# A change to a kernel

A Trainium2 kernel in raw Bass. Each change is traced through the code before it is run; then its result is given, and at the end why.

## The inputs

From the reference program:

~~~python
D_MODEL = 1024
BATCH = 1
SEQ = 256
DEPTH = 2
RET_WIDTH = D_MODEL // 2
RET_HEAD_DIM = 64
RET_HEADS = RET_WIDTH // RET_HEAD_DIM
DIFF_WIDTH = D_MODEL - RET_WIDTH
DIFF_HEAD_DIM = 64
DIFF_V_DIM = 2 * DIFF_HEAD_DIM
DIFF_HEADS = DIFF_WIDTH // DIFF_V_DIM
MIX_WIDTH = RET_WIDTH + DIFF_WIDTH
D_IN_PROJ = 4 * RET_WIDTH + 3 * DIFF_WIDTH
D_FF = -(-8 * D_MODEL // (3 * 256)) * 256
CHUNK = 128
Q_BLOCK = 128
EPS = 1e-6
CHUNK_2 = 64
HEAD_DIM = 64
NORM_EPS = 1e-6
A_HEADS = 4
A_W = A_HEADS * HEAD_DIM
A_LEFT_CHUNKS = 8
A_MAX_REL = 128
B_HEADS = 4
B_Q_LORA = 256
B_KV_LORA = 128
B_NOPE = 64
B_ROPE = 32
B_V = 64
ROPE_THETA = 10000.0
C_HEADS = 4
C_W = C_HEADS * HEAD_DIM
FORGET_BIAS_MEAN = 3.0
CONV_CH = 256
CONV_K = 31
N_BRANCH = 4
BRANCH_W = 256
D_FF_2 = 4 * D_MODEL
IN_SPLITS = (A_W, A_W, A_W,
             B_Q_LORA, B_KV_LORA, B_ROPE,
             C_W, C_W, C_W, C_HEADS,
             CONV_CH, CONV_CH)
IN_COLS = sum(IN_SPLITS)
_drawn_inputs = setup_inputs
def setup_inputs(seed=0):
    out = dict(first_inputs(seed))
    for name, value in second_inputs(seed + 1).items():
        if name != "x":
            out[name + "_2"] = value
    return out
def setup_inputs(seed=0):
    import zlib
    import numpy as np
    out = dict(_drawn_inputs(seed))
    spreads = {}
    factors = {'ret_norm_g': 4.038,
     'dq_norm_g': 3.789,
     'dk_norm_g': 3.652,
     'diff_norm_g': 3.439,
     'b_gate_2': 8.0,
     'rel_bias_2': 4.692,
     'g_q_lat_2': 8.0,
     'g_kv_lat_2': 7.835,
     'b_dw_2': 4.753,
     'g_conv_ln_2': 3.383,
     'b_conv_ln_2': 8.0}
    for name, (base, spread) in spreads.items():
        noise = np.random.default_rng([zlib.crc32(name.encode()), seed]).standard_normal(out[name].shape)
        drawn = base * np.exp(spread * noise) if base else spread * noise
        out[name] = __import__('jax').numpy.asarray(drawn.astype(out[name].dtype))
    for name, factor in factors.items():
        out[name] = (out[name] * factor).astype(out[name].dtype)
    return out
~~~

## The kernel

This version passes the check below. Parts that the changes do not touch are left out, as marked.

~~~python
from contextlib import ExitStack
import numpy as np
import concourse.bass as bass
from concourse import mybir
F32 = mybir.dt.float32
F32R = mybir.dt.float32r
I32 = mybir.dt.int32
ALU = mybir.AluOpType
ACT = mybir.ActivationFunctionType
AX = mybir.AxisListType
P = 128
SEQ = 256
R = SEQ // P
D = 1024
KT = D // P
DEPTH = 2
EPS = 1e-6
NB = 512
RING = 4
AHEAD = 3
LINE = 512
RETW, HD = 512, 64
# ... lines 23 to 27 left out
HALF = NB // 2
# ... lines 29 to 57 left out
C_ID, C_TRI, C_ANTI, C_DF, C_DB, C_DA = 0, 128, 256, 384, 896, 1408
C_MCH, C_MCA, C_INV, C_NEG, C_LI, C_OML, C_ONE = 1920, 2304, 2688, 2704, 2736, 2738, 2740
C_W = 2740 + 128
C_UP, C_LOW = C_DF, C_DF + SEQ
G_Q, G_K, G_D, G_R, G_W = 72, 74, 76, 78, 80
def shape_constants():
    c = np.zeros((P, C_W), np.float32)
# ... lines 65 to 75 left out
        c[:, C_DA + s * SEQ:C_DA + (s + 1) * SEQ] = np.abs(ahead - s * P)
    for at, unit in ((C_MCH, 64), (C_MCA, 1)):
        k = np.arange(P)
        c[:, at:at + P] = np.where(k[None, :] // unit <= p[:, None] // unit, 0.0, MASKED)
        q = P + p
        c[:, at + P:at + P + SEQ] = np.where(t[None, :] // unit <= q[:, None] // unit, 0.0, MASKED)
    c[:, C_INV:C_INV + 16] = 1.0 / (np.float32(10000.0) ** (np.arange(16, dtype=np.float32) / np.float32(16)))
    c[:, C_NEG:C_NEG + 32] = -0.5
    for l in range(DEPTH):
        li = 0.8 - 0.6 * np.exp(-0.3 * l)
        c[:, C_LI + l] = li
        c[:, C_OML + l] = 1.0 - li
    c[:, C_ONE:C_ONE + P] = 1.0
    return c
S_X, S_XM, S_XR = 0, 4, 6
S_Q, S_QR = 8, 40
S_NM, S_RS, S_RC = 72, 80, 88
S_O, S_OR, S_P, S_PR = 96, 112, 128, 136
S_L, S_LR = 144, 148
S_Z, S_M, S_A, S_LF = 152, 160, 168, 176
S_NM2, S_RS2, S_RC2 = 184, 188, 212
S_BN, S_MV, S_VR, S_X2 = 236, 248, 252, 254
# ... lines 98 to 104 stand in the diff
class Place:
    def __init__(self, e):
        self.e, self.base, self.k = e, {}, {}
    def now(self, name):
        return self.base.get(name, 0) + self.k.get(name, 0)
    def next(self, name, n=1):
        self.k[name] = self.k.get(name, 0) + n
        return self.now(name)
    def index(self, name):
        return self.k.get(name, 0)
    def rounds(self, n, per):
        base, k = dict(self.base), dict(self.k)
        with self.e.Fori(0, n) as i:
            for name, by in per.items():
                self.base[name] = i * by + base.get(name, 0)
            yield i
            grown = {x: self.k[x] - k.get(x, 0) for x in self.k if self.k[x] != k.get(x, 0)}
            assert grown == {x: y for x, y in per.items() if y}, (self.e, grown, per)
        self.base = base
        self.k = {x: k.get(x, 0) + n * per.get(x, 0) for x in {*k, *per}}
def bcast(row, at, n):
    return bass.AP(row.tensor, at, [[0, P], [1, n]])
def build(nc, t, out):
    with ExitStack() as ctx:
# ... lines 129 to 140 left out
        x = sb("x", [P, R, D])
        hT = sb("hT", [P, 2, KT, SEQ], F32R)
        hT_hi, hT_lo = hT[:, 0], hT[:, 1]
        cst = sb("cst", [P, C_W])
        small = sb("small", [P, B_W])
        gcols = sb("gcols", [P, G_W])
        ccols = sb("ccols", [P, DEPTH * 65])
        rope = sb("rope", [P, 2, R, 16])
        stat = sb("stat", [P, 256])
        lam = sb("lam", [P, 8])
# ... lines 151 to 162 left out
        sq1 = proj1[:, :, RV:RV + D]
# ... lines 164 to 170 left out
        mixed1 = over("mixed1", [P, R, D], 60)
# ... lines 172 to 185 left out
        mix2 = over("mix2", [P, R, D], 19.5)
# ... lines 187 to 202 left out
        convrow = cst[:, C_DF:C_DF + 768].rearrange("p (n c) -> p n c", n=3)
        ropetmp = cst[:, C_DF + 768:C_DF + 1024].rearrange("p (n c) -> p n c", n=4)
# ... lines 205 to 208 left out
        grows = over("grows", [G_W, P], 0)
        crows = over("crows", [P, DEPTH, P], 1)
        lrows = over("lrows", [P, 4, DEPTH * HD], 3)
        lprod = over("lprod", [P, 2, DEPTH * HD], 5)
        pos_i = over("pos_i", [P, R], 7, I32)
        ropet = over("ropet", [P, 6, R, 16], 8)
        gfin = over("gfin", [P, D], 64)
        outrow = over("outrow", [P, R, D], 32)
        ident = cst[:, C_ID:C_ID + P]
        junk = sb("junk", [P, NB])
        sum2.append(junk[:, :].rearrange("p (n t) -> p n t", n=2))
        bank = [ctx.enter_context(nc.psum_tensor(f"bank{i}", [P, NB], F32)) for i in range(8)]
        acc, turn, score = [bank[0:2], bank[2:4]], bank[4:6], bank[6:8]
        ident_in = sem("ident_in")
        consts_in = sem("consts_in")
        gains_in = sem("gains_in")
        small_in = sem("small_in")
        x_in = sem("x_in")
        x_rest_in = sem("x_rest_in")
# ... lines 228 to 234 left out
        turn_free = sem("turn_free")
# ... lines 236 to 246 left out
        act_done = sem("act_done")
# ... lines 248 to 252 left out
        act_job = sem("act_job")
# ... lines 254 to 274 left out
        def _(sp):
            q = Place(sp)
            sp.dma_start(ident, t["consts"][:, C_ID:C_ID + P]).then_inc(ident_in, 16)
            sp.dma_start(x[:, :, 0:NB], t["x"].rearrange("b (r p) d -> p (b r) d", p=P)[:, :, 0:NB]).then_inc(x_in, 16)
            def slab(*parts):
# ... lines 280 to 282 left out
                for dst, src in parts:
                    s = (q.index("slab") - 1) % RING
                    sp.dma_start(dst(w_raw[:, s]), src).then_inc(slab_in[s], 16)
            def rows(w, k0, n, c0, cols):
                def part(a, b):
                    src = w[(k0 + a) * P:(k0 + b) * P, bass.ds(c0, cols)]
                    return lambda s: s[:, a:b, 0:cols], src.rearrange("(c p) n -> p c n", p=P)
                if n == 1:
                    h = cols // 2
                    src = w[k0 * P:(k0 + 1) * P, :]
                    return [(lambda s: s[:, 0, 0:h], src[:, c0:c0 + h]),
                            (lambda s: s[:, 0, h:cols], src[:, c0 + h:c0 + cols])]
                return [part(0, n // 2), part(n // 2, n)]
            def halves(w, k0, c0):
                src = w[k0 * P:(k0 + 4) * P, bass.ds(c0, HALF)]
                return src.rearrange("(c p) n -> p c n", p=P)
            for l in q.rounds(DEPTH, dict(slab=len(KTS1))):
# ... lines 300 to 320 left out
            for l in q.rounds(DEPTH, dict(slab=len(KTS2))):
# ... lines 322 to 327 left out
                for n, (c0, cols) in enumerate(COLS2[2:], 2):
                    if n == 4:
                        sp.dma_start(hankel[:, :, :], bass.AP(
                            t["rel_ext"].tensor, l * (4 * 384), [[1, P], [384, 4], [1, SEQ]])).then_inc(layer_in, 16)
                        for row, name in enumerate(("b_dw_2", "g_conv_ln_2", "b_conv_ln_2")):
                            sp.dma_start(convrow[:, row, :], bcast(t[name], l * 256, 256)).then_inc(layer_in, 16)
                    for k0 in (0, 4):
                        slab(*rows(w["w_in"], k0, 4, c0, cols))
                for name in PRODUCTS:
# ... lines 337 to 340 left out
                    else:
                        n, b = ORDER[int(name[1]) // 2], int(name[1]) % 2
                        if name[0] == "G":
                            for k0 in (0, 4):
                                slab(*rows(w["w_gate"], k0, 4, n * D + b * NB, NB))
# ... lines 346 to 350 left out
                for i in q.rounds(UPS // 4, dict(slab=4)):
                    for b in range(4):
                        src = w["w_up"][:, bass.ds(i * (2 * NB) + b * HALF, HALF)].rearrange("(c p) n -> p c n", p=P)
                        slab((lambda s: narrow(s)[:, 0:4, :], src[:, 0:4, :]),
                             (lambda s: narrow(s)[:, 4:8, :], src[:, 4:8, :]))
# ... lines 356 to 358 left out
            for s in range(AHEAD):
                sp.wait_ge(lo_ready, q.next("slab"))
                sp.sem_inc(slab_in[s], 32)
            sp.wait_ge(acc_free, 2 + DEPTH * BLOCKS1 + DEPTH * BLOCKS2 - 2)
            sp.dma_start(gfin[:, :], bcast(t["g_final_2"], 0, D)).then_inc(x_in, 16)
# ... lines 364 to 367 left out
        def _(pe):
            q = Place(pe)
            pe.sem_inc(slab_used, RING)
            pe.wait_ge(ident_in, 16)
# ... lines 372 to 404 left out
            def turn_group(pieces, skip=0):
                pe.wait_ge(turn_free, q.next("turn"))
                b = turn[(q.index("turn") - 1) % 2]
                for src, col in pieces:
                    n, m = src.shape[0], src.shape[1]
                    tr = pe.transpose(b[0:m, col:col + n], src, ident[0:n, 0:n])
# ... lines 411 to 414 left out
                pe.wait_ge(turn_free, q.now("turn") + 2)
            def turn_model(src, groups, skip=0):
                for g in groups:
                    turn_group([(src[:, r, kt * P:(kt + 1) * P], (kt % 2) * SEQ + r * P)
                                for kt in (2 * g, 2 * g + 1) for r in range(R)], skip if g == groups[-1] else 0)
            def turn_x(b, skip=0):
                turn_model(x, (2 * b, 2 * b + 1), skip)
            def turn_added(skip=0):
                read_out(q.now("blk") - 1)
                turn_x(0, skip)
            def first_block(product, cols=NB):
                all_turned()
                a, last = open_block(), q.now("blk") - 1
                def turn_rest():
                    read_out(last)
                    turn_x(1)
                product(a, hT_hi, hT_lo, range(0, 4), cols, True, False, turn_rest)
                all_turned()
                product(a, hT_hi, hT_lo, range(4, 8), cols, False, True)
            def first_pair(product):
                all_turned()
                last, a = q.now("blk"), [open_block()]
                def turn_rest():
                    read_out(last)
                    turn_x(1)
                product(a[0], hT_hi, hT_lo, range(0, 4), NB, True, False, turn_rest)
                a.append(open_block())
                product(a[1], hT_hi, hT_lo, range(0, 4), NB, True, False)
                all_turned()
                for b in range(2):
                    product(a[b], hT_hi, hT_lo, range(4, 8), NB, False, True)
            def turn_pair(qsrc, ksrc):
                return turn_group([(qsrc(0), 0), (qsrc(1), P), (ksrc(0), 2 * P), (ksrc(1), 3 * P)])
# ... lines 448 to 460 stand in the diff
                def diff_scores(h):
                    for m in range(2):
                        b = score_bank()
                        pe.wait_ge(turn_free, group["diff", h] + 2)
                        for r in range(R):
                            mm = pe.matmul(b[:, r * SEQ:(r + 1) * SEQ], qkT1[64 * m:64 * m + 64, h, rows_of(r)],
                                           qkT1[64 * m:64 * m + 64, h, SEQ:2 * SEQ], start=True, stop=True)
                        mm.then_inc(scores, 1)
                def turn_combined(h):
                    pe.wait_ge(dve_ready, q.next("dve"))
                    group["comb", h] = turn_group([(comb1[:, h % 2, r, kt * P:(kt + 1) * P], kt * SEQ + r * P)
                                                   for kt in range(R) for r in range(R)])
                def diff_values(h):
                    pe.wait_ge(turn_free, group["comb", h] + 2)
                    if h == 0:
                        read_out(projection[3])
                    pe.wait_ge(turn_free, q.next("turn"))
                    o = turn[(q.index("turn") - 1) % 2]
                    for r in range(R):
                        for kt in range(R):
                            mm = pe.matmul(o[:, r * P:(r + 1) * P], combT1[:, h % 2, kt, rows_of(r)],
# ... lines 482 to 595 left out
                for _i in q.rounds(5, dict(slab=4, blk=2, turn=2)):
                    for _ in range(2):
# ... lines 598 to 613 left out
            pe.wait_ge(consts_in, 16)
            q.next("probs", DEPTH * DH)
            for l in q.rounds(DEPTH, dict(slab=len(KTS2), blk=BLOCKS2, turn=TURNS2, scores=12, pool=2, dve=6, hid=UPS,
# ... lines 617 to 684 left out
                def side():
# ... lines 686 to 690 left out
                    for g in range(2):
                        pe.wait_ge(turn_free, q.next("turn"))
                        for h in (2 * g, 2 * g + 1):
                            mm = pe.matmul(turn[(q.index("turn") - 1) % 2][:, (h % 2) * SEQ:(h % 2 + 1) * SEQ],
                                           cst[:, C_ANTI:C_ANTI + P], hankel[:, h, :], start=True, stop=True)
# ... lines 696 to 705 left out
                    tri, ones = cst[:, C_TRI:C_TRI + P], cst[:, C_ONE:C_ONE + P]
# ... lines 707 to 731 left out
                def product(*args):
                    slab_product(*args)
                    for _ in range(PLAN2.get(next(slabs), 0)):
# ... lines 735 to 784 left out
                read_out(last)
                turn_x(1)
                first.append((open_block(), up_slab()))
                hidden(*first[1], range(0, 4))
                for g in range(2):
                    pe.wait_ge(turn_free, q.now("turn") + 1 + g)
                    for opened in first:
                        hidden(*opened, range(4 + 2 * g, 6 + 2 * g))
                for _ in range(2):
                    hidden_block()
                for _i in q.rounds(UPS // 4 - 1, dict(slab=4, blk=4)):
                    for _ in range(4):
                        hidden_block()
                for b in range(2):
                    a = open_block()
                    for n in range(8):
                        if b == 0:
                            pe.wait_ge(hid_lo, q.next("hid", 2))
                        slab_product(a, hid2T_hi, hid2T_lo, range(4 * n, 4 * n + 4), NB, n == 0, n == 7)
                        if b == 1 and n == 1:
                            turn_added(skip=1)
                q.next("blk")
# ... lines 807 to 821 stand in the diff
            def split_hi(kts=4):
                s = q.index("slab") % RING
                q.next("slab")
                act.wait_ge(slab_in[s], q.next(f"in{s}", 32))
                act.wait_ge(slab_used, q.now("slab"))
                act.copy(w_hi[:, s, 0:kts, :], w_raw[:, s, 0:kts, :]).then_inc(hi_ready, 1)
            def used(n):
                act.wait_ge(slab_used, q.next("used", n) + RING)
            def block_of():
                q.next("blk")
                return acc[(q.index("blk") - 1) % 2]
            def read_out(blk):
                act.wait_ge(acc_free, blk + 2)
            def next_turn(skip=0):
                act.wait_ge(turned, q.next("turn") + skip)
                b = turn[(q.index("turn") - 1) % 2]
                q.next("turn", skip)
                return b
            def take_hi(dst):
                b = next_turn()
                n = dst.shape[1] * dst.shape[2]
                act.copy(dst, b[:, 0:n].rearrange("p (c n) -> p c n", n=SEQ)).then_inc(turn_hi, 1)
            def take_model(src_tiles, gain=None, skip=0):
                b = next_turn(skip)
                for j, kt in enumerate(src_tiles):
                    g = gcols[:, bass.ds(gain + kt, 1)]
                    ins = act.activation(hT_hi[:, kt, :], b[:, j * SEQ:(j + 1) * SEQ], ACT.Copy, scale=g)
                ins.then_inc(turn_hi, 1)
            def square_x(b):
                for r in range(R):
                    ins = act.activation(junk[:, :], x[:, r, b * NB:(b + 1) * NB], ACT.Square,
                                         accum_out=stat[:, S_X + 2 * b + r:S_X + 2 * b + r + 1])
                    step(ins) if r == 0 else ins.then_inc(squares, 1)
                act.wait_ge(squares, q.next("squares"))
            def take_x1(gain):
                take_model((4, 5), gain)
                take_model((6, 7), gain)
                read_out(q.now("blk"))
                square_x(1)
            def added(b, gain, n=2):
                if b == 1:
                    take_model((0, 1), gain)
                    take_model((2, 3), gain)
                used(n)
                block_of()
                if b == 0:
# ... lines 868 to 887 stand in the diff
            per = dict(slab=len(KTS1), used=len(KTS1), blk=BLOCKS1, turn=TURNS1,
                       soft=DH, rstd=7, squares=9, scores=16,
                       **{f"in{s}": 32 * len(KTS1) // RING for s in range(RING)})
            per1 = dict(per, step=STEPS_ACT1)
            loop4 = dict(slab=4, used=4, blk=2, **{f"in{s}": 32 for s in range(RING)})
            for l in q.rounds(DEPTH, per1):
                ahead = iter(KTS1[AHEAD:] + KTS1[:AHEAD])
                def splits(n):
                    for _ in range(n):
                        split_hi(next(ahead))
                projection = [q.now("blk") + n for n in range(len(COLS1) + 1)]
                def take_proj(at, n, function=ACT.Copy):
                    used(n)
                    a = block_of()
                    act.wait_ge(acc_free, q.now("blk") + 1)
                    for r in range(R):
                        ins = act.activation(proj1[:, r, at:at + NB], a[r][:, :], function, scale=rstd[r])
                    ins.then_inc(acc_free, 1)
                def take(dst, src):
                    b = next_turn()
                    act.wait_ge(turn_free, q.now("turn") + 1)
                    act.copy(dst, src(b)).then_inc(turn_free, 1)
                def take_outputs(at):
                    take(mixed1[:, :, at:at + P], lambda b: b[:, 0:R * P].rearrange("p (r c) -> p r c", r=R))
                def take_pair(j, gain=None):
# ... lines 913 to 916 left out
                    else:
                        hold(act)
                        act.activation(qkT1[:, j, 0:SEQ], b[:, 0:SEQ], ACT.Copy,
                                       scale=gcols[:, bass.ds(l + gain, 1)])
# ... lines 921 to 923 left out
                def mixed_hi(kt, gain):
                    b = next_turn()
                    hold(act)
                    act.activation(hT_hi[:, kt:kt + 2, :], b[:, :].rearrange("p (c n) -> p c n", n=SEQ), ACT.Copy,
                                   scale=gcols[:, bass.ds(l + gain, 1)]).then_inc(turn_hi, 1)
                def decays(heads):
                    for h in heads:
                        act.activation(decay[h][:, 0:SEQ], cst[:, C_LOW:C_LOW + SEQ], ACT.Exp,
                                       scale=small[:, bass.ds(l * 8 + B_DB + h, 1)])
                        act.activation(decay[h][:, SEQ:2 * SEQ], cst[:, C_UP:C_UP + SEQ], ACT.Exp,
                                       scale=small[:, bass.ds(l * 8 + B_DF + h, 1)]).then_inc(decay_arg, 1)
                def exponentials(h):
                    act.wait_ge(soft_ready, q.next("soft"))
                    for m in range(2):
                        for r in range(R):
                            n = 4 * (h % 2) + 2 * m + r
                            ins = act.activation(soft1[:, h % 2, m, r * SEQ:(r + 1) * SEQ],
                                                 soft1[:, h % 2, m, r * SEQ:(r + 1) * SEQ], ACT.Exp,
                                                 scale=HD ** -0.5, bias=stat[:, S_NM + n:S_NM + n + 1],
# ... lines 943 to 966 left out
                for h in range(2):
                    take_pair(h, G_Q)
                splits(1)
                take_pair(2, G_Q)
                exponentials(0)
                act.wait_ge(consts_in, 16)
# ... lines 973 to 976 left out
                take_pair(3, G_Q)
# ... lines 978 to 1006 left out
                mixed_hi(0, G_D)
                mixed_hi(2, G_D)
# ... lines 1009 to 1024 left out
                def gate(first=False):
                    used(2)
                    a = block_of()
                    for r in range(R):
                        ins = act.activation(gate1[:, r, :], a[r][:, 0:HALF], ACT.Silu, scale=rstd[r])
                    ins.then_inc(act_done, 1)
                splits(2)
                act.wait_ge(rstd_ready, q.next("rstd", 6))
                for i in q.rounds(5, dict(loop4, turn=2)):
                    for j in range(2):
                        gate()
                        split_hi()
                        split_hi()
                        take_hi(hid1T_hi[:, bass.ds(i * 4 + 2 * j, 2), :])
                for _ in range(20):
# ... lines 1040 to 1048 left out
                take_model((0, 1), l * 16 + 16)
                take_model((2, 3), l * 16 + 16, skip=1)
# ... lines 1051 to 1053 left out
            per2 = dict(slab=len(KTS2), used=len(KTS2), blk=BLOCKS2, turn=TURNS2, soft=12, act_job=1,
                        rstd=4, squares=5, conv=1, hid=UPS, step=STEPS_ACT2,
                        **{f"in{s}": 32 * len(KTS2) // RING for s in range(RING)})
            for l in q.rounds(DEPTH, per2):
                ahead = iter(KTS2[AHEAD:] + KTS2[:AHEAD])
                def splits(n):
                    for _ in range(n):
                        split_hi(next(ahead))
# ... lines 1062 to 1064 left out
                def take_block(dst, cols, scales, n):
# ... lines 1066 to 1068 left out
                    for r in range(R):
                        ins = act.activation(dst(r), a[r][:, 0:cols], ACT.Copy, scale=scales[r])
                    ins.then_inc(acc_free, 1)
                def load_gate_bias(u):
                    act.dma_start(bgate[:, u % 2, :], bcast(
                        t["b_gate_2"], l * (NBR * D) + ORDER[u // 2] * D + (u % 2) * NB, NB)).then_inc(bgate_in[u % 2], 16)
# ... lines 1075 to 1083 left out
                def exponentials(h):
                    act.wait_ge(soft_ready, q.next("soft"))
                    for r, (a, z) in enumerate(((0, P), (P, 3 * P))):
                        n = 2 * (h % 2) + r
                        ins = act.activation(soft2[:, h % 2, a:z], soft2[:, h % 2, a:z], ACT.Exp,
# ... lines 1089 to 1091 left out
                def latents():
                    read_out(projection[4])
                    n = 0
                    for src in (p_b[:, :, QL - AV:QL - AV + 256], p_c[:, :, 0:P]):
                        for r in range(R):
                            ins = act.activation(junk[:, 0:src.shape[2]], src[:, r, :], ACT.Square,
# ... lines 1098 to 1102 left out
                    for c in range(2):
                        ins = act.activation(lat_hi[:, c, :], b[:, c * SEQ:(c + 1) * SEQ], ACT.Copy,
                                             scale=ccols[:, bass.ds(l * 65 + 62 + c, 1)])
                    ins.then_inc(turn_hi, 1)
                    b = next_turn()
                    act.activation(lat_hi[:, 2, :], b[:, 0:SEQ], ACT.Copy,
                                   scale=ccols[:, bass.ds(l * 65 + 64, 1)]).then_inc(turn_hi, 1)
                def heads(first, end):
                    for h in range(first, end + 2):
# ... lines 1112 to 1122 left out
                        if h == end + 1 == 5:
                            act.wait_ge(act_job, q.next("act_job"))
                            step(act.activation(stat[:, S_A:S_A + 8], stat[:, S_A:S_A + 8], ACT.Exp))
                            act.activation(stat[:, S_A:S_A + 8], stat[:, S_A:S_A + 8], ACT.Ln,
                                           bias=1.0).then_inc(act_done, 1)
                        yield
                def side():
                    read_out(projection[1])
                    act.activation(p_conv[:, :, 256:512], p_conv[:, :, 256:512], ACT.Sigmoid).then_inc(act_done, 1)
# ... lines 1132 to 1167 left out
                def latent_product(n):
                    if n == 0:
                        act.wait_ge(rstd_ready, q.next("rstd"))
                    dst = (lambda r: qB[:, r].rearrange("p h d -> p (h d)"), lambda r: kvB[:, r, :])[n]
                    take_block(dst, (384, 512)[n], lat[n], 1)
                def gate(u):
# ... lines 1174 to 1176 left out
                    act.activation(gate2[:, u % 2], term2[:, :, :], ACT.Sigmoid).then_inc(act_done, 1)
# ... lines 1178 to 1192 left out
                for s in range(40):
# ... lines 1194 to 1197 left out
                    for _ in range(PLAN2.get(s, 0)):
# ... lines 1199 to 1213 left out
                for i in q.rounds(UPS // 4, dict(loop4, blk=4, hid=4)):
                    for j in range(4):
                        cross()
                        split_hi()
                        hidden_hi(i * 8 + 2 * j, j)
                for _ in range(UPS):
# ... lines 1220 to 1225 left out
                take_model((0, 1), l * 16 + 48)
                take_model((2, 3), l * 16 + 48, skip=1)
# ... lines 1228 to 1234 left out
        def _(dve):
# ... lines 1236 to 1241 left out
            def step(ins):
                ins.then_inc(dve_step, 1)
                dve.wait_ge(dve_step, q.next("step"))
            def split_lo(kts=4):
                s = q.index("slab") % RING
                dve.wait_ge(hi_ready, q.next("slab"))
                dve.tensor_tensor(w_lo[:, s, 0:kts, :], w_raw[:, s, 0:kts, :],
                                  w_hi[:, s, 0:kts, :].bitcast(F32), ALU.subtract).then_inc(lo_ready, 1)
# ... lines 1250 to 1263 left out
            def take_lo(dst, hi):
                b = next_hi()
                n = dst.shape[1] * dst.shape[2]
                dve.tensor_tensor(dst, b[:, 0:n].rearrange("p (c n) -> p c n", n=SEQ), hi.bitcast(F32),
                                  ALU.subtract).then_inc(turn_free, 1)
            def lo_with_gain(lo, hi, src, gain):
                return dve.scalar_tensor_tensor(lo, src, gain, hi.bitcast(F32), ALU.mult, ALU.subtract)
            def take_model(tiles, gain, skip=0):
                b = next_hi()
                for j, kt in enumerate(tiles):
                    ins = lo_with_gain(hT_lo[:, kt, :], hT_hi[:, kt, :], b[:, j * SEQ:(j + 1) * SEQ],
                                       gcols[:, bass.ds(gain + kt, 1)])
                ins.then_inc(turn_free, 1 + skip)
                q.next("turn", skip)
# ... lines 1278 to 1281 left out
                                            a[r][:, :], ALU.add)
                ins.then_inc(acc_free, 1)
            def mean(dst, src, n):
                dve.tensor_scalar(dst, src, 1.0 / n, EPS, ALU.mult, ALU.add).then_inc(mean_ready, 1)
            def mean_x():
                dve.wait_ge(squares, q.next("squares", 2))
                step(dve.tensor_tensor(stat[:, S_XM:S_XM + 2], stat[:, S_X:S_X + 2], stat[:, S_X + 2:S_X + 4], ALU.add))
                mean(stat[:, S_XM:S_XM + 2], stat[:, S_XM:S_XM + 2], D)
            def take_x1(gain):
                take_model((4, 5), gain)
                take_model((6, 7), gain)
                mean_x()
            def added(b, gain, n=2):
                if b == 1:
                    take_model((0, 1), gain)
                    take_model((2, 3), gain)
                used(n)
                add_x(b)
            def root():
                dve.wait_ge(rstd_ready, q.next("rstd"))
            def per_head(at, r, heads, width):
                return stat[:, at + r * heads:at + (r + 1) * heads].unsqueeze(2).to_broadcast([P, heads, width])
# ... lines 1304 to 1320 stand in the diff
                step(dve.tensor_scalar(ropet[:, 0, r, :], cst[:, C_INV:C_INV + 16], ropet[:, 5, r, 0:1], None, ALU.mult))
            ang, turns, red = ropet[:, 0], ropet[:, 1], ropet[:, 2]
            step(dve.tensor_scalar(turns, ang, 1.0 / (2 * np.pi), 12582912.0, ALU.mult, ALU.add))
            step(dve.tensor_scalar(turns, turns, 12582912.0, None, ALU.subtract))
            parts = (6.28125, 0.0019350051879882812, 3.0199159819e-07)
            step(dve.scalar_tensor_tensor(red, turns, -parts[0], ang, ALU.mult, ALU.add))
            step(dve.scalar_tensor_tensor(red, turns, -parts[1], red, ALU.mult, ALU.add))
            step(dve.scalar_tensor_tensor(red, turns, -parts[2], red, ALU.mult, ALU.add))
            step(dve.tensor_scalar(rope[:, 1], red, 3.1415925, -3.1415925, ALU.min, ALU.max))
# ... lines 1330 to 1339 stand in the diff
                              ALU.mult).then_inc(decays_in, 1)
            step(dve.tensor_tensor(lam[:, 0:DEPTH], lam[:, 0:DEPTH], lam[:, DEPTH:2 * DEPTH], ALU.subtract))
            step(dve.tensor_tensor(lam[:, 0:DEPTH], lam[:, 0:DEPTH], cst[:, C_LI:C_LI + DEPTH], ALU.add))
            step(dve.tensor_scalar(lam[:, 0:DEPTH], lam[:, 0:DEPTH], -1.0, None, ALU.mult))
            loop4 = dict(slab=4, used=4, blk=2)
            for l in q.rounds(DEPTH, dict(slab=len(KTS1), used=len(KTS1), blk=BLOCKS1, turn=TURNS1,
                                          turn_hi=4 + 4 + 11 + 4, squares=9, rstd=7, act_done=11, scores=16,
                                          decay=RH, probs=DH, step=STEPS_DVE1)):
                ahead = iter(KTS1[AHEAD:] + KTS1[:AHEAD])
                def splits(n):
                    for _ in range(n):
                        split_lo(next(ahead))
                def soften(h):
                    for m in range(2):
                        dve.wait_ge(scores, q.next("scores"))
                        slope = 2.0 ** (-8.0 * (h + 1) / DH)
                        dve.scalar_tensor_tensor(soft1[:, h % 2, m, :], cst[:, C_DA:C_DA + R * SEQ],
                                                 -slope * HD ** 0.5, score[m][:, :], ALU.mult, ALU.add
                                                 ).then_inc(scores_out, 1)
                    dve.wait_ge(scores_out, q.now("scores") + 2)
                    at = S_NM + 4 * (h % 2)
                    step(dve.tensor_reduce(stat[:, at:at + 4], soft1[:, h % 2].rearrange("p m (r k) -> p (m r) k", r=R),
# ... lines 1362 to 1364 left out
                def combine(h):
# ... lines 1366 to 1368 left out
                    step(dve.tensor_scalar(stat[:, at + 2:at + 4], stat[:, at + 2:at + 4], lam[:, bass.ds(l, 1)], None, ALU.mult))
# ... lines 1370 to 1387 left out
                def means(at, src, heads, d):
                    dve.wait_ge(squares, q.next("squares"))
                    n = R * heads
                    step(dve.tensor_reduce(stat[:, at:at + n], src.rearrange("p r (h d) -> p r h d", d=d),
                                           AX.X, ALU.add))
                    mean(stat[:, at:at + n], stat[:, at:at + n], d)
                def over_rms(dst, src, at, heads, d):
                    for r in range(R):
                        ins = dve.tensor_tensor(dst[:, r, :].rearrange("p (h d) -> p h d", d=d),
                                                src[:, r, :].rearrange("p (h d) -> p h d", d=d),
# ... lines 1398 to 1403 left out
                def mixed_lo(kt, gain):
                    dve.wait_ge(turn_free, q.now("turn") + 2)
                    b = next_hi()
                    lo_with_gain(hT_lo[:, kt:kt + 2, :], hT_hi[:, kt:kt + 2, :], b[:, :].rearrange("p (c n) -> p c n", n=SEQ),
                                 gcols[:, bass.ds(l + gain, 1)]).then_inc(turn_free, 1)
# ... lines 1409 to 1432 left out
                dve.wait_ge(consts_in, 16)
# ... lines 1434 to 1448 left out
                v = mixed1[:, :, NB:D]
                over_rms(v, v, S_PR, DH, DVD).then_inc(dve_ready, 1)
                splits(1)
                mixed_lo(0, G_D)
                mixed_lo(2, G_D)
# ... lines 1454 to 1471 left out
                def up():
                    used(2)
                    a = block_of()
                    dve.wait_ge(act_done, q.next("act_done"))
# ... lines 1476 to 1482 left out
                for i in q.rounds(5, dict(loop4, turn=2, turn_hi=2, act_done=2)):
                    for j in range(2):
                        up()
                        split_lo()
                        split_lo()
                        take_lo(hid1T_lo[:, bass.ds(i * 4 + 2 * j, 2), :], hid1T_hi[:, bass.ds(i * 4 + 2 * j, 2), :])
                for _ in range(20):
# ... lines 1490 to 1495 left out
                take_model((0, 1), l * 16 + 16)
                take_model((2, 3), l * 16 + 16, skip=1)
# ... lines 1498 to 1500 left out
            for l in q.rounds(DEPTH, dict(slab=len(KTS2), used=len(KTS2), blk=BLOCKS2, turn=TURNS2,
                                          turn_hi=2 + 4 + 4 + 4 + 4, squares=5, rstd=4, act_done=10, hid=UPS, scores=12,
                                          heads=3, layer_in=64, bgate0=64, bgate1=64, step=STEPS_DVE2)):
                ahead = iter(KTS2[AHEAD:] + KTS2[:AHEAD])
                def splits(n):
                    for _ in range(n):
                        split_lo(next(ahead))
                projection = [q.now("blk") + n for n in range(len(COLS2) + 3)]
                done = q.now("act_done")
                q.next("act_done", 2 + 2 * NBR)
# ... lines 1511 to 1513 left out
                def lo_of(dst, hi):
                    dve.wait_ge(turn_free, q.now("turn") + 2)
                    take_lo(dst, hi)
                def soften(h):
                    dve.wait_ge(scores, q.next("scores"))
                    bias = abias[:, h, :] if h < 4 else cst[:, C_MCA:C_MCA + 384] if h < 8 else cst[:, C_MCH:C_MCH + 384]
# ... lines 1520 to 1551 left out
                def heads(first, end):
                    for h in range(first, end + 2):
# ... lines 1554 to 1563 left out
                        if h == end + 1 == 5:
                            dve.wait_ge(acc_free, projection[5] + 2)
                            for r in range(R):
                                step(dve.tensor_tensor(z[:, 4 * r:4 * r + 4], p_c[:, r, CF - KL:CF - KL + 4],
                                                       small[:, bass.ds(l * 4 + B_FB, 4)], ALU.add))
                            step(dve.tensor_scalar(m, z, -1.0, None, ALU.mult))
                            dve.tensor_tensor(a8, m, z, ALU.min).then_inc(act_job, 1)
# ... lines 1571 to 1574 left out
                def side():
                    dve.wait_ge(act_done, done + 1)
# ... lines 1577 to 1585 left out
                    for g in range(2):
                        b = next_turn()
                        v = b[:, :].rearrange("p (h k) -> p h k", h=2)
                        dve.tensor_tensor(abias[:, 2 * g:2 * g + 2, 0:P], v[:, :, P:2 * P],
                                          cst[:, C_MCH:C_MCH + P].unsqueeze(1).to_broadcast([P, 2, P]), ALU.add)
                        dve.tensor_tensor(abias[:, 2 * g:2 * g + 2, P:3 * P], v,
                                          cst[:, C_MCH + P:C_MCH + 3 * P].unsqueeze(1).to_broadcast([P, 2, SEQ]),
# ... lines 1593 to 1596 left out
                    dve.wait_ge(act_done, done + 2)
# ... lines 1598 to 1604 left out
                    one = cst[:, C_ONE:C_ONE + 8].rearrange("p (r h) -> p r h", r=R)
# ... lines 1606 to 1641 left out
                def taps():
                    for k in range(TAPS):
                        for c in range(2):
                            w = ccols[:, bass.ds(l * 65 + 2 * k + c, 1)]
                            src = uT[:, c, k:k + SEQ]
                            if k == 0:
                                ins = dve.tensor_scalar(yT[:, c, :], src, w, None, ALU.mult)
                            else:
                                dve.wait_ge(dve_step, q.now("step") - 1)
                                ins = dve.scalar_tensor_tensor(yT[:, c, :], src, w, yT[:, c, :], ALU.mult, ALU.add)
# ... lines 1652 to 1673 left out
                def branch_product(u, gates):
                    used(1)
                    a = block_of()
                    dve.wait_ge(act_done, done + 2 + gates)
                    cols = slice((u % 2) * NB, (u % 2 + 1) * NB)
                    for r in range(R):
                        dst = mix2[:, r, cols] if u < 2 else term2[:, r, :]
                        ins = dve.tensor_tensor(dst, gate2[:, u % 2, r, :], a[r][:, :], ALU.mult)
# ... lines 1682 to 1699 left out
                for s in range(40):
# ... lines 1701 to 1704 left out
                    for _ in range(PLAN2.get(s, 0)):
# ... lines 1706 to 1708 left out
                    if s >= TAPS_FROM:
                        for _ in range(TAPS_EACH):
# ... lines 1711 to 1736 left out
                for i in q.rounds(UPS // 4, dict(loop4, blk=4, hid=4)):
                    for j in range(4):
                        hidden_sum(j)
                        split_lo()
                        hidden_lo(i * 8 + 2 * j, j)
                for _ in range(UPS):
                    next(ahead)
                root()
                step(dve.tensor_tensor(stat[:, S_X2:S_X2 + 2], stat[:, S_XR:S_XR + 2], stat[:, S_XR:S_XR + 2], ALU.mult))
                splits(9)
                used(8)
                add_down(0)
                take_model((0, 1), l * 16 + 48)
                take_model((2, 3), l * 16 + 48, skip=1)
                splits(6)
                used(8)
                add_down(1, 2)
                q.next("blk")
            mean_x()
            root()
            dve.wait_ge(x_in, 32)
            for r in range(R):
                ins = dve.scalar_tensor_tensor(outrow[:, r, :], x[:, r, :], rstd[r], gfin[:, :], ALU.mult, ALU.mult)
            ins.then_inc(out_ready, 1)
# ... lines 1761 to 1766 stand in the diff
                pool.tensor_tensor(dst, src, half[:, 0:n], ALU.pow).then_inc(rstd_ready, 1)
            def root_x():
                root(stat[:, S_XR:S_XR + 2], stat[:, S_XM:S_XM + 2], 2)
            def step(ins):
                ins.then_inc(pool_step, 1)
                pool.wait_ge(pool_step, q.next("step"))
            pool.wait_ge(small_in, 16 * SMALL_LOADS)
            for l in q.rounds(DEPTH, dict(mean=7, outputs=2, decay=RH, blk=BLOCKS1, step=STEPS_POOL1)):
                def diagonals(heads):
                    for h in heads:
                        pool.wait_ge(decay_arg, q.next("decay"))
                        pool.tensor_tensor(decay[h][:, P:SEQ], decay[h][:, P:SEQ], decay[h][:, 3 * P:2 * SEQ],
                                           ALU.mult).then_inc(decay_ready, 1)
                root_x()
                root(stat[:, S_QR:S_QR + 16], stat[:, S_Q:S_Q + 16], 16)
                root(stat[:, S_QR + 16:S_QR + 32], stat[:, S_Q + 16:S_Q + 32], 16)
                diagonals(range(6))
                root(stat[:, S_PR:S_PR + 8], stat[:, S_P:S_P + 8], 8)
                diagonals((6, 7))
                pool.wait_ge(acc_free, q.now("blk") + 7 + 2)
                for c in range(2):
# ... lines 1788 to 1795 left out
            for l in q.rounds(DEPTH, dict(mean=4, blk=BLOCKS2, step=STEPS_POOL2)):
# ... lines 1797 to 1833 left out
def kernel(**inputs):
# ... lines 1835 to 1838 left out
    arrays["consts"] = shape_constants()
    pairs = [inputs[name][l].reshape(-1, P) for two in (("attn_norm_g", "ffn_norm_g"), ("g_mix_2", "g_ffn_2"))
             for l in range(DEPTH) for name in two]
    heads = [inputs[name][l] for name in ("dq_norm_g", "dk_norm_g", "diff_norm_g", "ret_norm_g") for l in range(DEPTH)]
    arrays["gain_rows"] = np.concatenate([*pairs, inputs["g_final_2"].reshape(-1, P),
                                          *(np.tile(g, P // g.shape[0]).reshape(1, P) for g in heads)])
    arrays["conv_rows"] = np.concatenate([inputs[name].reshape(DEPTH, -1, P)
                                          for name in ("w_dw_2", "g_q_lat_2", "g_kv_lat_2")], axis=1)
    arrays["vectors"] = np.concatenate([inputs[name].reshape(-1) for name in _VECTORS])
    arrays["pos_cols"] = np.ascontiguousarray(inputs["positions_2"].reshape(R, P).T)
# ... lines 1849 to 1852 left out
    out = nc.dram_tensor("out", (1, SEQ, D), F32, kind="ExternalOutput").ap()
# ... lines 1854 to 1856 left out
~~~

## The check

Each version is built for the chip and then run in the instruction-level simulator with its race detector on. The run must end, and the outputs must be finite and agree with the reference within bounds. A version can fail by a data race, a semaphore race, a deadlock, NaN or inf, wrong values, a read of memory that it has not written, or a refusal by the build. The simulator fills memory that was never written with NaN and refuses most reads of bytes that still belong to an earlier tile. The race detector takes semaphore waits and drains, with what follows from them, as order. Queue order serves between TensorE's matmuls and transposes, except in the row-tile case below; on another engine it does not order a compute instruction's write after an earlier compute instruction's read, whatever the distance. It also counts as data races, when nothing orders them, two engines on one PSUM bank and 32-partition quadrant, reads included; two matmuls from different row tiles of one tiling mode into one bank and quadrant; and two Pool instructions in which different Q7 cores both read or both write the same 16 partitions, the cores being counted from each operand's start partition. A wait on an engine's compute instruction covers its earlier compute instructions. Most reads of SBUF or PSUM bytes last written under another tensor's name are refused, padding included.

## Change 1, to the kernel above

~~~diff
--- before.py
+++ after.py
@@ -98,7 +98,7 @@
 STEPS_ACT1, STEPS_ACT2 = 4, 8
 STEPS_DVE1, STEPS_DVE2 = 27, 86
 STEPS_POOL1, STEPS_POOL2 = 2, 24
-SMALL_LOADS = 5
+SMALL_LOADS = 4
 B_DF, B_DB, B_FB = 0, 16, 32
 B_W = 40
 L_W = 4 * DEPTH * HD
@@ -448,13 +448,11 @@
             def score_bank():
                 pe.wait_ge(scores_out, q.next("scores"))
                 return score[(q.index("scores") - 1) % 2]
-            pe.wait_ge(gains_in, 16)
+            pe.wait_ge(gains_in, 16 * 2)
             turn_group([(grows[:, :], 0)])
-            pe.wait_ge(small_in, 16 * SMALL_LOADS)
             turn_group([(crows[0:65, l, :], l * 65) for l in range(DEPTH)])
             pe.wait_ge(x_in, 16)
             turn_x(0)
-            pe.wait_ge(x_rest_in, 16)
             for l in q.rounds(DEPTH, dict(slab=len(KTS1), blk=BLOCKS1, turn=TURNS1, scores=16, dve=9)):
                 projection = [q.now("blk") + n for n in range(len(COLS1) + 1)]
                 group, item = {}, {}
@@ -807,15 +805,10 @@
         @block.scalar
         def _(act):
             q = Place(act)
-            def load(dst, src, signal=small_in):
-                act.dma_start(dst, src).then_inc(signal, 16)
-            load(grows[:, :], t["gain_rows"], gains_in)
-            load(small[:, :], bcast(t["vectors"], 0, B_W))
-            load(lrows[:, :, :].rearrange("p n d -> p (n d)"), bcast(t["vectors"], B_W, L_W))
-            load(cst[:, C_INV:C_W], t["consts"][:, C_INV:C_W])
-            load(pos_i[:, :], t["pos_cols"])
-            load(crows[0:65, :, :], t["conv_rows"].rearrange("l k p -> k l p"))
-            load(x[:, :, NB:D], t["x"].rearrange("b (r p) d -> p (b r) d", p=P)[:, :, NB:D], x_rest_in)
+            act.dma_start(grows[:, :], t["gain_rows"]).then_inc(gains_in, 16)
+            act.dma_start(crows[0:65, :, :], t["conv_rows"].rearrange("l k p -> k l p")).then_inc(gains_in, 16)
+            act.wait_ge(ident_in, 16)
+            act.activation(junk[:, 0:1], ident[:, 0:1], ACT.Copy, scale=ident[:, 0:1])
             def step(ins):
                 ins.then_inc(act_step, 1)
                 act.wait_ge(act_step, q.next("step"))
@@ -868,20 +861,21 @@
                     read_out(q.now("blk"))
                     square_x(0)
             rstd = [stat[:, S_XR + r:S_XR + r + 1] for r in range(R)]
-            act.wait_ge(small_in, 16 * SMALL_LOADS)
-            act.activation(small[:, B_DF:B_DF + 32], small[:, B_DF:B_DF + 32], ACT.Exp).then_inc(act_done, 1)
-            act.wait_ge(act_job, q.next("act_job"))
-            act.activation(lam[:, 0:4], lam[:, 0:4], ACT.Exp).then_inc(act_done, 1)
             q.next("turn", 2)
             act.wait_ge(turn_free, 4)
             take_model((0, 1), 0)
             take_model((2, 3), 0)
             split_hi()
-            load(cst[:, P:C_INV], t["consts"][:, P:C_INV], consts_in)
+            act.dma_start(cst[:, P:C_INV], t["consts"][:, P:C_INV]).then_inc(consts_in, 16)
+            split_hi()
+            act.wait_ge(small_in, 16 * SMALL_LOADS)
+            act.activation(small[:, B_DF:B_DF + 32], small[:, B_DF:B_DF + 32], ACT.Exp).then_inc(act_done, 1)
+            act.wait_ge(act_job, q.next("act_job"))
+            act.activation(lam[:, 0:4], lam[:, 0:4], ACT.Exp).then_inc(act_done, 1)
+            for _ in range(AHEAD - 2):
+                split_hi()
             act.wait_ge(act_job, q.next("act_job"))
             act.activation(rope[:, :, :, :], rope[:, :, :, :], ACT.Sin).then_inc(act_done, 1)
-            for _ in range(AHEAD - 1):
-                split_hi()
             act.wait_ge(x_in, 16)
             square_x(0)
             act.wait_ge(x_rest_in, 16)
@@ -1304,17 +1298,20 @@
             rstd = [stat[:, S_XR + r:S_XR + r + 1] for r in range(R)]
             b = next_turn()
             dve.tensor_copy(gcols[:, :], b[:, 0:G_W]).then_inc(turn_free, 1)
-            dve.wait_ge(turn_free, 3)
-            dve.wait_ge(small_in, 16 * SMALL_LOADS)
-            step(dve.tensor_tensor(gcols[:, G_Q:G_Q + DEPTH], gcols[:, G_Q:G_Q + DEPTH], gcols[:, G_K:G_K + DEPTH], ALU.mult))
-            step(dve.tensor_tensor(gcols[:, G_D:G_D + DEPTH], gcols[:, G_D:G_D + DEPTH], cst[:, C_OML:C_OML + DEPTH], ALU.mult))
             b = next_turn()
             dve.tensor_copy(ccols[:, :], b[:, 0:DEPTH * 65]).then_inc(turn_free, 1)
+            dve.wait_ge(turn_free, 4)
+            take_model((0, 1), 0)
+            take_model((2, 3), 0)
+            split_lo()
             dve.wait_ge(small_in, 16 * SMALL_LOADS)
             for n in range(2):
                 step(dve.tensor_tensor(lprod[:, n, :], lrows[:, 2 * n, :], lrows[:, 2 * n + 1, :], ALU.mult))
             dve.tensor_reduce(lam[:, 0:4], lprod[:, :, :].rearrange("p n (l d) -> p (n l) d", l=DEPTH), AX.X,
                               ALU.add).then_inc(act_job, 1)
+            split_lo()
+            step(dve.tensor_tensor(gcols[:, G_Q:G_Q + DEPTH], gcols[:, G_Q:G_Q + DEPTH], gcols[:, G_K:G_K + DEPTH], ALU.mult))
+            step(dve.tensor_tensor(gcols[:, G_D:G_D + DEPTH], gcols[:, G_D:G_D + DEPTH], cst[:, C_OML:C_OML + DEPTH], ALU.mult))
             posf = ropet[:, 5, :, 0]
             step(dve.tensor_copy(posf, pos_i[:, :]))
             for r in range(R):
@@ -1330,10 +1327,7 @@
             step(dve.tensor_scalar(ropet[:, 3], rope[:, 1], -1.0, None, ALU.mult))
             step(dve.tensor_tensor(ropet[:, 3], ropet[:, 3], rope[:, 1], ALU.max))
             dve.tensor_scalar(rope[:, 0], ropet[:, 3], -1.0, float(np.pi / 2), ALU.mult, ALU.add).then_inc(act_job, 1)
-            dve.wait_ge(turn_free, 4)
-            take_model((0, 1), 0)
-            take_model((2, 3), 0)
-            for _ in range(AHEAD):
+            for _ in range(AHEAD - 2):
                 split_lo()
             dve.wait_ge(act_done, q.next("act_done", 3))
             dve.tensor_scalar(small[:, B_DF:B_DF + 32], small[:, B_DF:B_DF + 32], -1.0, None,
@@ -1761,6 +1755,12 @@
         @block.gpsimd
         def _(pool):
             q = Place(pool)
+            pool.wait_ge(x_in, 16)
+            pool.dma_start(x[:, :, NB:D], t["x"].rearrange("b (r p) d -> p (b r) d", p=P)[:, :, NB:D]).then_inc(x_rest_in, 16)
+            for dst, src in ((cst[:, C_INV:C_W], t["consts"][:, C_INV:C_W]), (small[:, :], bcast(t["vectors"], 0, B_W)),
+                             (lrows[:, :, :].rearrange("p n d -> p (n d)"), bcast(t["vectors"], B_W, L_W)),
+                             (pos_i[:, :], t["pos_cols"])):
+                pool.dma_start(dst, src).then_inc(small_in, 16)
             half = cst[:, C_NEG:C_NEG + 32]
             def root(dst, src, n):
                 pool.wait_ge(mean_ready, q.next("mean"))
~~~

### Trace

1. The hunks in order.
   - `SMALL_LOADS` goes from 5 to 4.
   - PE preamble: `gains_in` threshold 16 becomes 32; the waits on `small_in` and `x_rest_in` go.
   - ACT preamble: only `grows`, `crows` and later `cst[:, P:C_INV]` are loaded by ACT; a one-column activation into `junk` after `ident_in` is new.
   - ACT start-up order: `take_model` and two `split_hi` now precede the `small_in` wait and the Exps; a third split precedes the Sin.
   - DVE: gain copies, `take_model` and a split move ahead of the `small_in` work; the G_Q and G_D steps move later.
   - DVE: the old place of `take_model` goes, and the last split loop becomes `AHEAD - 2`.
   - Pool: it waits `x_in`, loads `x[:, :, NB:D]` on `x_rest_in`, then four loads on `small_in`.

2. Semaphore totals. `gains_in` receives 16 from `grows` and 16 from `crows`, and PE waits 32, the full sum, so both have landed. `small_in` receives four increments of 16: the `cst` tail, `small`, `lrows`, `pos_i`. The threshold is 16 * 4 = 64, again the full sum. The Trainium skill's DMA page says that only a full count means all data landed; both thresholds are full counts.

3. Does PE still know that `crows` is written before it transposes it? `turn_group([(crows[0:65, l, :], l * 65) ...])` now follows `gains_in` at 32, which includes the `crows` load. This closes. The other PE operand, `ident`, is covered by `pe.wait_ge(ident_in, 16)`.

4. Can start-up deadlock? ACT: `turn_free` 4, two take_models, split 1, split 2, `small_in` 64, Exp, `act_job` 1, Exp, split 3, `act_job` 2, Sin. DVE: two copies, `turn_free` 4, two take_models, lo split 1, `small_in` 64, products, `act_job` 1, lo split 2, rope, `act_job` 2, lo split 3, `act_done` 3. Lo split 2 needs hi split 2, which ACT issues before its `act_job` 1 wait. Lo split 3 needs hi split 3, before `act_job` 2. `slab_used` starts at RING = 4 from PE. Pool waits only `x_in`, an SP load. No cycle appears, and both sides still make 3 splits.

5. Does the new `junk[:, 0:1]` write collide with `square_x`, which writes `junk`? Before `square_x(0)` ACT waits for `act_job` 2. DVE signals that after its `take_model`, whose `next_hi` takes ACT's `turn_hi`, and after `split_lo` waits `hi_ready`; both signals come from ACT instructions after the warm-up. A wait on an engine's compute instruction covers its earlier compute instructions, so the warm-up is complete. Its operands are legal: SBUF input, a [P, 1] scale, ACT engine.

6. Are the moved DVE reads in order? `take_model` reads `gcols` columns 0 to 3; `dve.wait_ge(turn_free, 4)` covers both copies (initial 2 plus one each). ACT waits the same value before reading. The G_Q and G_D steps write columns 72 up, away from the columns read, and read `cst[:, C_OML...]` after `small_in` 64. This closes too.

7. Who writes `x[:, :, NB:D]`, and which reader is ordered? The writer is now `pool.dma_start(x[:, :, NB:D], ...).then_inc(x_rest_in, 16)`, issued after `x_in` 16. ACT still has `act.wait_ge(x_rest_in, 16)` ahead of its layer loop. PE lost its own wait. `turn_x(0)` is groups 0 and 1, kt 0 to 3, columns 0 to 511, so `x_in` is enough there.

8. Where does PE first read columns 512 to 1023? In `turn_rest`, `read_out(last)` then `turn_x(1)`, which is groups 2 and 3, kt 4 to 7. In layer 0, if `first_block` is the entry, `a, last = open_block(), q.now("blk") - 1` leaves `last` = 0. By the ACT form, `read_out` is `acc_free >= blk + 2`, so the threshold is 2. SP's `acc_free` wait, `2 + DEPTH * BLOCKS1 + ...`, shows that 2 is the initial credit. The PE definition and the credit's own line are left out. The wait thus orders PE after no block in the first trip. If `first_pair` is the entry, `last = q.now("blk")` is taken before the open and is 0 too.

9. Does some other wait carry `x_rest_in` to PE transitively? The first product, `range(0, 4)`, uses one slab and needs the first slab's `lo_ready`. That comes from DVE's first `split_lo`, which needs ACT's first `split_hi`, `turn_hi` and `turned`. All of these stand before ACT's `x_rest_in` wait. `turn_group` for turns 5 and 6 waits `turn_free` 5 and 6; the four start-up groups with the credit 2 supply 6. DVE gives those in its moved `take_model` calls, before even `small_in`.

10. Could a later start-up slab supply the order? PE runs `turn_rest` within the first product, on the first slab, so a later slab comes too late. `small_in` 64 does not help: DVE waits for it only after its two `take_model` calls and its first `split_lo`, and PE's own wait on it is gone. The Trainium skill's DMA page states that two DMAs through one engine are not ordered and that completion is not FIFO per issuing engine.

11. Could ACT provide the credit after its wait? The hunk ends with `act.wait_ge(x_rest_in, 16)` and `per = dict(...)` is the next line, so no increment stands between. ACT's `take_x1` consumes `take_model((4, 5), ...)`, the result of PE's transposes, so ACT's use lies downstream of the unordered read. The call site of `first_block` and lines 372 to 404 are left out. Nothing printed there orders PE against `x_rest_in`.

12. Other removed PE coverage: the `C_ONE` columns, formerly under PE's `small_in` wait, are read by PE only in the second model, after DVE signals that follow DVE's `small_in` wait. That closes.

13. Weighing. Counts, `crows`, `junk`, the reordered gains and the start-up order all hold. The layer-0 transposes of `x[:, r, 512:1024]` read bytes that a Pool DMA writes, with no printed wait between them. The DMA is now issued later, and PE reaches the read sooner. The pair is unordered on every schedule; if the DMA is also late, NaN fill would be transposed, but the race is the first expected report. The forecast is a data race on the second half of `x`.

Verdict before the run: it fails with a data race (chance of passing: 10 in 100).

### Result

The version failed with a data race.

~~~text
RaceCondition: Single-core race (core 0)
READ(x) without proper synchronization with prior op WRITE(x) that updates x_rest_in to 16, but this READ only waited on x_rest_in >= 0. The prior op is SDMA packets on SWDGE queue 0 (qPoolDynamic) engines 0,1,2,3,4,5,6,7,8,9,10,11,12,13,14,15 (#0 on engine 0).
Prior Instruction I-9506 :  PL DMACopy wait:S[x_in]>=16 out=[dt.float32@x_set+512:[[2048, 128], [1024, 2], [1, 512]]] in=[dt.float32@in_x_set+512:[[1024, 128], [131072, 2], [1, 512]]] queue=qPoolDynamic mode=Copy oob_is_err=True cce_op=AluOpType.bypass single_packet=False ant_dge_precooked=False  update:S[x_rest_in]+=16
Current Instruction I-1494 :  PE Matmult wait:S[turn_free]>=R[PE_tmp_1491] out=[dt.float32@bank4_set:[[512, 128], [1, 128]]] in=[dt.float32@cst_set:[[2868, 128], [1, 128]], dt.float32@x_set+512:[[2048, 128], [1, 128]]] start_tensor_calc=True stop_tensor_calc=True is_transpose=True tile_size=(128, 128) tile_position=(0, 0) 
~~~

## Trying a fix

Steps 7 and 8 found this: I-9506 is Pool's `x` load on `x_rest_in`, I-1494 PE's transpose at `x_set+512`, counting 0. The deleted PE wait set it off. `turn_x(1)` must wait for 16; placing that inside `turn_x` covers every printed caller and keeps `turn_x(0)` early.

~~~diff
--- before.py
+++ after.py
@@ -419,4 +419,6 @@
                                 for kt in (2 * g, 2 * g + 1) for r in range(R)], skip if g == groups[-1] else 0)
             def turn_x(b, skip=0):
+                if b == 1:
+                    pe.wait_ge(x_rest_in, 16)
                 turn_model(x, (2 * b, 2 * b + 1), skip)
             def turn_added(skip=0):
~~~

Every printed PE transpose of columns 512 to 1023 now follows all 16 increments of the Pool load, so the pair is ordered. Pool issues that load after `x_in` alone, so no cycle forms. The count stays at 16, and repeated waits pass in later layers. What remains is a second fault behind the first, perhaps in a left-out line that relied on PE's removed `small_in` wait; the printed readers have their own order, so passing is likely. Chance of passing: 87 in 100.

The patched version passed the check.

The pass bears out the cause: ordering PE behind the full `x_rest_in` count removes the report. The patch cures the fault for the printed callers; it was not run on a chip. `turn_x(0)` still has no wait on `x_rest_in`, as in the change. Only the first wait on `x_rest_in` adds order. Its repeats in later layers meet a count already reached. The printed code shows no other place to mend.

## Why change 1 failed

A reader must be ordered after a load's completion, as by a wait on its full completion count, its own or through another engine's, because no partial count means that the data has landed; the rule is in the Trainium skill's DMA page. Before the change, `pe.wait_ge(x_rest_in, 16)` in the PE preamble gave that order. A chip is exposed too: PE could transpose old bytes of `x` if the DMA is late.

The trace in hindsight. The forecast was right, by the real cause. Steps 7 to 10 decided it: the lost PE wait, the threshold of `read_out`, and the chains of `turn_free` and of the first slab's `lo_ready`, which do not pass `x_rest_in`.

Step 8 rested on the left-out PE `read_out` and left the entry open between `first_block` and `first_pair`; step 11 also left lines 372 to 404 open. The message settles that no unseen line orders the pair, and the patched version passes with the wait inside `turn_x`, which both entries call. Step 12 says where PE reads `C_ONE` while parts of PE's code are left out; the pass shows no unordered read of it. Step 4 leaves out Pool's own wait on `small_in` ahead of its layer loop; Pool has issued the four loads by then, so no cycle forms.

To carry over. When a consumer's wait on a load's semaphore is deleted, find that consumer's first use of those bytes and check that the remaining waits carry the load's full completion count.
